# A change to a kernel

A Trainium2 kernel in Tile. Each change is traced through the code before it is run; then its result is given, and at the end why.

## The inputs

From the reference program:

~~~python
D_MODEL = 1024
BATCH = 1
SEQ = 256
DEPTH = 1
HEAD_DIM = 64
CONV_CH = 256
CONV_WIDTH = 31
N_Q_HEADS = 12
N_KV_HEADS = 4
Q_PER_KV = N_Q_HEADS // N_KV_HEADS
NSA_WIDTH = N_Q_HEADS * HEAD_DIM
MIX_WIDTH = CONV_CH + NSA_WIDTH
KV_WIDTH = N_KV_HEADS * HEAD_DIM
CMP_LEN = 32
CMP_STRIDE = 16
CMP_HIDDEN = 256
SEL_BLOCK = 64
SEL_TOPK = 8
WINDOW = 512
Q_BLOCK = 64
N_BRANCH = 3
FORCED_BONUS = 1000.0
D_FF = -(-8 * D_MODEL // (3 * 256)) * 256
IN_COLS = 2 * CONV_CH + NSA_WIDTH + 6 * KV_WIDTH + N_BRANCH * N_Q_HEADS
EPS = 1e-6
DEPTH_2 = 2
N_MIXERS = 2
N_RWKV_LAYERS = (DEPTH_2 + 1) // 2
N_DSA_LAYERS = DEPTH_2 // 2
N_META = 16
D_FF_2 = 2816
NORM_EPS = 1e-6
ROPE_DIM = HEAD_DIM // 4
ROPE_THETA = 500000.0
RWKV_HEADS = D_MODEL // HEAD_DIM
D_DECAY_LORA = 64
D_AAA_LORA = 64
D_GATE_LORA = 160
RWKV_LN_EPS = 64e-5
ATT_HEADS = D_MODEL // HEAD_DIM
ATT_KV_HEADS = 4
ATT_GROUP = ATT_HEADS // ATT_KV_HEADS
IDX_HEADS = 8
IDX_DIM = 64
TOPK_MAX = 256
Q_BLOCK_2 = 128
def setup_inputs(seed=0):
    out = dict(first_inputs(seed))
    for name, value in second_inputs(seed + 1).items():
        if name != "x":
            out[name + "_2"] = value
    return out
def setup_inputs(seed=0):
    import zlib
    import numpy as np
    out = dict(_drawn_inputs(seed))
    spreads = {}
    factors = {'conv_b': 3.152,
     'conv_ln_b': 4.774,
     'cmp_k_pe': 4.954,
     'rk_w1_2': 3.674,
     'rk_w2_2': 3.62,
     'rk_k_k_2': 3.376,
     'rk_lnx_g_2': 3.051,
     'rk_lnx_b_2': 2.901,
     'at_q_g_2': 8.0,
     'at_k_g_2': 8.0}
    for name, (base, spread) in spreads.items():
        noise = np.random.default_rng([zlib.crc32(name.encode()), seed]).standard_normal(out[name].shape)
        drawn = base * np.exp(spread * noise) if base else spread * noise
        out[name] = jnp.asarray(drawn.astype(out[name].dtype))
    for name, factor in factors.items():
        out[name] = (out[name] * factor).astype(out[name].dtype)
    return out
~~~

## The kernel

This version passes the check below. Parts that the changes do not touch are left out, as marked.

~~~python
import math
from contextlib import ExitStack
import numpy as np
import concourse.bass as bass
import concourse.tile as tile
from concourse import mybir
from concourse._compat import with_exitstack
F32 = mybir.dt.float32
F32R = mybir.dt.float32r
F16 = mybir.dt.float16
AF = mybir.ActivationFunctionType
OP = mybir.AluOpType
# ... lines 13 to 15 left out
SEQ = 256
# ... lines 17 to 23 left out
for _name, _w in [("attn_norm", 8), ("ffn_norm", 8), ("final_norm", 8),
# ... lines 25 to 27 left out
                  ("lnx_g", 8), ("lnx_b", 8), ("q_g", 1), ("k_g", 1),
# ... lines 29 to 34 left out
for _k, _group in enumerate([
        [("ident", 128), ("ones", 128), ("bones", 128)],
        [("dist", 384), ("cmpb", 360), ("slope", 180), ("qsl", 6)],
        [("smask", 128), ("reset", 272), ("comp", 128), ("mask4", 64), ("id2", 64), ("m8u", 64)],
        [("causal", 416), ("ropec", 272), ("ropes", 272), ("perm", 128), ("hones", 2)]]):
    _n = 0
    for _name, _w in _group:
        CST[_name] = (_k, _n, _w)
        _n += _w
    NCST.append(_n)
def alibi_slopes(n):
    def pow2(m):
        start = 2.0 ** (-8.0 / m)
        return [start ** (i + 1) for i in range(m)]
    c = 2 ** math.floor(math.log2(n))
    s = pow2(n) if c == n else pow2(c) + pow2(2 * c)[0::2][: n - c]
    return np.asarray(s, dtype=np.float32)
# ... lines 52 to 58 stand in the diff
        c[k][:, o:o + w] = v.reshape(128, w)
    put("ident", np.eye(128, dtype=np.float32))
    put("ones", np.ones((128, 128), np.float32))
    same = (p[:, None] // 64 == p[None, :] // 64).astype(np.float32)
    put("bones", same)
    dist = np.zeros((128, 384), np.float32)
    for off, qt, nk in ((0, 0, 128), (128, 1, 256)):
        d = (qt * 128 + p[:, None] - np.arange(nk)[None, :]).astype(np.float32)
        dist[:, off:off + nk] = np.where(d >= 0, d, np.float32(1e30))
    put("dist", dist)
    n = np.arange(15)
    cb = np.zeros((128, 2, 12, 15), np.float32)
    sl = np.zeros((128, 12, 15), np.float32)
    qsl = np.zeros((128, 6), np.float32)
    for qt in range(2):
        tq = qt * 128 + p
        dd = tq[:, None].astype(np.float32) - (n[None, :] * 16 + np.float32(15.5))
        ok = n[None, :] * 16 + 31 <= tq[:, None]
        for h in range(12):
            g, r = divmod(h, 3)
            b, t = g % 2, (g // 2) * 3 + r
            cb[:, qt, b * 6 + t] = np.where(ok, dd, np.float32(1e32))
# ... lines 81 to 85 left out
    ca = np.zeros((128, 416), np.float32)
# ... lines 87 to 89 left out
    inv = (np.float32(500000.0) ** (-np.arange(0, 16, 2, dtype=np.float32) / np.float32(16))).astype(np.float32)
    ang = np.arange(T2, dtype=np.float32)[None, :] * inv[:, None]
    rc = np.ones((128, T2), np.float32)
    rs = np.zeros((128, T2), np.float32)
    pm = np.zeros((128, 128), np.float32)
# ... lines 95 to 107 left out
    put("smask", np.where(t < 64, (s < t), (s <= t - 64)).astype(np.float32))
    m4 = np.zeros((128, 2, 2, 16), np.float32)
    for i in range(16):
        for b in (0, 32):
            m4[b + i, :, 0] = i < np.arange(16)
            m4[b + i, :, 1] = i <= np.arange(16)
    put("mask4", m4)
    q = np.arange(64)[None, :]
    put("id2", (p[:, None] % 64 == q).astype(np.float32))
    m8 = (p[:, None] % 64) // 8 == q // 8
    put("m8u", m8.astype(np.float32))
    r = np.ones((128, T2), np.float32)
    for c0, _ in CHUNKS:
        r[:, c0] = 0.0
    put("reset", r)
    cm = np.zeros((128, 8, 16), np.float32)
# ... lines 124 to 130 stand in the diff
@with_exitstack
def network(ctx: ExitStack, tc, A, out, phases, dbg_full):
    nc = tc.nc
    cons = ctx.enter_context(tc.tile_pool(name="cons", bufs=1))
    xp = ctx.enter_context(tc.tile_pool(name="xp", bufs=2))
    sm = ctx.enter_context(tc.tile_pool(name="sm", bufs=2))
    psp = ctx.enter_context(tc.tile_pool(name="psp", bufs=8, space=PSUM))
    H = cons.tile([128, 8, T2], F32, name="H")
    vec = cons.tile([128, NVEC], F32, name="vec")
    csts = {}
    def load_const(i, pool):
        csts[i] = pool.tile([128, NCST[i]], F32, name=f"cst{i}")
        nc.sync.dma_start(csts[i], A[f"cst{i}"])
# ... lines 144 to 146 left out
    epsr = cons.tile([128, 1], F32, name="epsr")
    nc.vector.memset(epsr, 64e-5)
    def V(name, i=0, n=1):
        o, w = VEC[name]
        return vec[:, o + i:o + i + n]
# ... lines 152 to 154 left out
    ident, ones, bones = C("ident"), C("ones"), C("bones")
    def ps_tile():
        return psp.tile([128, 512], F32, name="ps")
    def in_turn(items, every=1, lead=0):
        live, n = [], 0
        items = iter(items)
        more = True
        while more or live:
            if more and (n == 0 or (n >= lead and (n - lead) % every == 0)):
                g = next(items, None)
                more = g is not None
                if more:
                    live.extend(g if isinstance(g, tuple) else (g,))
            n += 1
            live = [g for g in live if next(g, live) is not live]
    W_ = {"n": 0, "raw": (2, 4)}
# ... lines 171 to 177 left out
    wp = [ctx.enter_context(tc.tile_pool(name="wp", bufs=3, reuse_waits="tile", side="right"))]
    def more_weights():
        W_["ctx"] = ExitStack()
        wp.append(W_["ctx"].enter_context(tc.tile_pool(name="wq", bufs=3, reuse_waits="tile", side="right")))
# ... lines 182 to 184 left out
    def weight_tiles(names=("raw", "whi", "wlo")):
        i = W_["n"] % len(wp)
        W_["n"] += 1
        return [wp[i].tile([128, 1024], F32 if name == "raw" else F32R, name=name,
                           bufs=W_["raw"][i] if name == "raw" else None) for name in names]
    def stream(src, parts=128):
        his, los = [], []
        for c in range(0, src.shape[-1], 1024):
            n = min(1024, src.shape[-1] - c)
            raw, hi, lo = (x[:parts, :n] for x in weight_tiles())
            nc.sync.dma_start(raw, src[:, c:c + n])
            split(hi, lo, raw)
            his.append(hi)
            los.append(lo)
        return Cols(his), Cols(los)
    def mm3(ps, whi, wlo, xhi, xlo, nk):
        for k in range(nk):
            nc.tensor.matmul(ps, whi(k), xhi(k), start=(k == 0), stop=False)
            nc.tensor.matmul(ps, whi(k), xlo(k), start=False, stop=False)
            nc.tensor.matmul(ps, wlo(k), xhi(k), start=False, stop=(k == nk - 1))
    def split(hi, lo, src):
        nc.scalar.activation(hi, src, AF.Copy)
        nc.vector.tensor_tensor(lo, src, hi.bitcast(F32), op=OP.subtract)
    class Stats:
# ... lines 209 to 215 left out
        def add(self, c, src, t, g=1.0):
            if c == 0:
                nc.scalar.activation(self.acc[:, t], src, AF.Square, scale=g)
            elif c < 7:
                sq = sm.tile([128, T2], F32, name="sq")[:, t]
# ... lines 221 to 250 left out
    class Prep:
        def __init__(self, g, t0, T):
            self.g, self.t0, self.T = g, t0, T
            self.xhi = xp.tile([128, 8, T2], F32R, name="xhi")
            self.xlo = xp.tile([128, 8, T2], F32R, name="xlo")
# ... lines 256 to 269 left out
    class FinalPrep:
        def __init__(self):
            self.T = T2
            self.xhi = xp.tile([128, 8, T2], F32R, name="xhi")
            self.xlo = xp.tile([128, 8, T2], F32R, name="xlo")
# ... lines 275 to 321 left out
    def add_out(o, ps, scale, t0, T, nxt):
        h = H[:, o, t0:t0 + T]
        nc.vector.scalar_tensor_tensor(h, ps, scale, h, op0=OP.mult, op1=OP.add)
        nxt.chunk(o)
    def project_out(w, kx, nxt, t0, T, ws=(), ahead=()):
        n = w.shape[0]
        cols = w.shape[2] // 8
        for u in range(n):
            hi, lo = ws[u] if u < len(ws) else stream(w[u])
            if u == n - 1:
                nxt.first = [stream(a) for a in ahead]
            for i in range(8 // n):
                ps = ps_tile()[:, :T]
                mm3(ps, lambda k: hi[:, k * cols + i * 128:k * cols + (i + 1) * 128],
                    lambda k: lo[:, k * cols + i * 128:k * cols + (i + 1) * 128],
                    lambda k: kx[k][0], lambda k: kx[k][1], len(kx))
                add_out(u * (8 // n) + i, ps, 1.0, t0, T, nxt)
    def ffn(prep, wgu, wd, scale, t0, mk_next):
        T = prep.T
        first = getattr(prep, "first", ())
        with tc.tile_pool(name="ffn", bufs=2, reuse_waits="tile") as fp:
# ... lines 343 to 362 left out
            nxt = mk_next()
# ... lines 364 to 370 left out
    def mixing1(prep, mk_next):
        T = SEQ
        with tc.tile_pool(name="m1", bufs=1, reuse_waits="tile") as mp, \
                tc.tile_pool(name="m1w", bufs=2, reuse_waits="tile") as wk:
# ... lines 375 to 380 left out
            gates = mp.tile([128, 2, 36], F32, name="gates")
# ... lines 382 to 404 left out
            def conv():
# ... lines 406 to 418 left out
                pm_ = ps_tile()[:, :T]
# ... lines 420 to 424 left out
                sq = wk.tile([128, 2, T], F32, name="csq", bufs=1)
# ... lines 426 to 462 left out
                w1 = [w.bitcast(F32) for i in range(2) for w in weight_tiles(("whi", "wlo"))]
# ... lines 464 to 495 left out
            def gate():
                ps = tile_z(*stream(A["wgate"]), 0, cols=36, m=36)
                yield
                gT = wk.tile([128, T], F32, name="kr")[:36]
                nc.vector.tensor_tensor(gT, ps, rs[:36], op=OP.mult)
                yield
                pg = ps_tile()[:, :72].rearrange("p (a b) -> p a b", a=2)
# ... lines 503 to 534 left out
            def cmp_branch(qt):
# ... lines 536 to 562 left out
                        w = xp.tile([128, 8, T2], F32R, name="xlo" if b else "xhi").bitcast(F32)
                        pcT.append(w[:15, :6, :T])
                for i in range(4):
                    pt = ps_tile()[:15, :384].rearrange("p (h q) -> p h q", h=3)
# ... lines 567 to 569 left out
            def head(t, b):
# ... lines 571 to 588 left out
                for qt in range(2):
                    for br in range(2):
                        nc.scalar.activation(sbs[qt][:, br], sbs[qt][:, br], AF.Exp, scale=-1.0,
                                             bias=st[:, 0, qt, br:br + 1], accum_out=st[:, 1, qt, br:br + 1])
# ... lines 593 to 634 left out
            nxt = mk_next()
# ... lines 636 to 638 left out
    def rwkv(prep, mk_next):
        T = T2
        with tc.tile_pool(name="rk", bufs=1, reuse_waits="tile") as rp, \
                tc.tile_pool(name="rkw", bufs=2, reuse_waits="tile") as wk:
            load_const(2, rp)
            kT = rp.tile([128, 8, T], F32, name="kT")
            kk = rp.tile([128, 8, T], F32, name="kk")
# ... lines 646 to 652 left out
            ws = [stream(A["wk"][j]) for j in range(6)]
            prep.finish()
            hn_ctx = ExitStack()
            hp = hn_ctx.enter_context(tc.tile_pool(name="rkh", bufs=2, reuse_waits="tile"))
# ... lines 657 to 659 left out
            def mixer(i, pool):
                nb = 1 if pool is hp else None
                xhi = pool.tile([128, 8, T], F32R, name="xhi", bufs=nb)
                xlo = pool.tile([128, 8, T], F32R, name="xlo", bufs=nb)
# ... lines 664 to 686 left out
            def lora(i, x, w):
# ... lines 688 to 690 left out
                split(wah[:, i], wal[:, i], tw)
            def lora2(j):
                w2 = rp.tile([64, 256], F32, name="w2")
                nc.sync.dma_start(w2, A["lora2"][j])
                w2h = rp.tile([64, 256], F32R, name="w2h", bufs=2)
                w2l = rp.tile([64, 256], F32R, name="w2l", bufs=2)
                split(w2h, w2l, w2)
                return w2h, w2l
            def glora(i, x):
                n = (128, 32)[i]
                ps = cols(stream(A["g1a" if i == 0 else "g1b"]), x, n, 0, n)
                tg = hp.tile([128, T], F32, name="tw", bufs=1)[:n]
                nc.scalar.activation(tg, ps, AF.Tanh, scale=0.5)
                nc.vector.tensor_scalar(tg, tg, 0.5, 0.5, op0=OP.mult, op1=OP.add)
                split(g1h[:n, i], g1l[:n, i], tg)
            pn = ps_tile()[:16, :T]
            comp = C("comp")
            sqs = []
            def key(j, ps):
                sq = hp.tile([128, T], F32, name="ksa", bufs=2)
                nc.scalar.activation(sq, ps, AF.Square, scale=V("k_k", j))
                nc.scalar.activation(kT[:, j], ps, AF.Copy)
                nc.scalar.activation(kk[:, j], ps, AF.Copy, scale=V("k_k", j))
                sqs.append(sq)
            def key_sum(j):
                nc.tensor.matmul(pn, comp[:, j * 16:(j + 1) * 16], sqs[j], start=(j == 0), stop=(j == 7))
            xk, chunk = mixer(2, xp)
            pss = [ps_tile()[:, :T] for j in range(4)]
            def shift(c):
                if c < 8:
                    nc.vector.scalar_tensor_tensor(hn[:, c, 1:], H[:, c], V("g01", c), prep.rs,
                                                   op0=OP.mult, op1=OP.mult)
                    eng = nc.gpsimd if c else nc.vector
                    eng.tensor_tensor(xx[:, c], hn[:, c, 0:T], hn[:, c, 1:], op=OP.subtract)
            with tc.manual_schedule(engines={mybir.EngineType.DVE}):
                shift(0)
                for c in range(8):
                    shift(c + 1)
                    chunk(c, nc.vector)
                    for j in range(4):
                        dense(pss[j], ws[j], xk, c, c + 1)
# ... lines 732 to 736 left out
            xw = mixed(1, xp)
            for j in range(4, 8):
                ps = cols(ws[j] if j < 6 else stream(A["wk"][j]), xk, 128)
                key_sum(j - 1)
                key(j, ps)
                if j == 5:
                    wl = stream(A["lora1"])
                    xa = mixed(4, hp)
            key_sum(7)
            rn = wk.tile([128, T], F32, name="ksq")[:16]
            nc.scalar.activation(rn, pn, AF.Sqrt)
            nc.vector.tensor_scalar(rn, rn, 1e-12, None, op0=OP.max)
            nc.vector.reciprocal(rn, rn)
            lora(0, xw, wl)
            xv = mixed(3, xp)
            lora(1, xa, wl)
            xg = mixed(5, hp)
            xr = mixed(0, xp)
            w2s = [lora2(0)]
# ... lines 756 to 775 stand in the diff
            A4 = rq.tile([128, 8, 2, 16], F32, name="A4")
            AR4 = rq.tile([128, 8, 2, 2, 16], F32, name="AR4")
            BK4 = rq.tile([128, 8, 2, 32], F32, name="BK4")
            V4 = rq.tile([128, 8, 16], F32, name="V4")
            ZF = rq.tile([128, 8, 2, 64], F32, name="ZF")
            nc.gpsimd.memset(AR4, 0.0)
            nc.gpsimd.memset(BK4, 0.0)
            sp_ = sctx.enter_context(tc.tile_pool(name="rks", bufs=2, reuse_waits="tile"))
            zs = []
            for i in range(4):
                z = sp_.tile([128, 2, 64], F32, name=f"Z{i}", bufs=1)
# ... lines 787 to 795 stand in the diff
                return ap[:, :256].rearrange("p (c t) -> p c t", c=4)
            def hsl(h):
                return slice(h * 64, (h + 1) * 64)
            def pair(j):
                w2h, w2l = w2s[j]
                ur = stream(A["wr"][j])
                sw, sa = full("sw"), full("sa")
                for i, s in enumerate((sw, sa)):
                    ps = ps_tile()[:, :T]
                    sl = slice(i * 128, (i + 1) * 128)
                    mm3(ps, lambda k: w2h[:, sl], lambda k: w2l[:, sl], lambda k: wah[:, i], lambda k: wal[:, i], 1)
                    nc.scalar.activation(s, ps, AF.Tanh, bias=half[:, i, j:j + 1], scale=0.5)
                kn, k_ = kk[:, j], kT[:, j]
# ... lines 809 to 811 left out
                for s in (sw, sa):
                    nc.vector.tensor_scalar(s, s, 0.5, 0.5, op0=OP.mult, op1=OP.add)
                lw, lp, W = full("lw"), full("lp"), full("W")
                nc.vector.tensor_tensor_scan(lw, C("reset"), sw, 0.0, op0=OP.mult, op1=OP.add)
                nc.gpsimd.tensor_tensor(lp, lw, sw, op=OP.subtract)
                yield
                dense(pr, ur, xr, 2, 4)
                wends = sp_.tile([128, 4], F32, name="wends", bufs=3)
                nc.scalar.activation(W, lw, AF.Exp, scale=ec)
                nc.scalar.activation(wends, lw[:, 63:256:64], AF.Exp, scale=ec)
                nc.scalar.activation(lp, lp, AF.Exp, scale=ec)
                Wi = lw
                nc.scalar.activation(Wi, lw, AF.Exp, scale=-ec)
                am = sw
                nc.vector.tensor_scalar(am, sa, 1.0, V("k_a", j), op0=OP.subtract, op1=OP.mult)
                pb = ps_tile()[:, :T]
                spread_to(pb, j, parts)
                nc.vector.tensor_tensor(kn, kn, pb, op=OP.mult)
                yield
                dense(pr, ur, xr, 4, 6)
                uv = stream(A["wv"][j])
                if j < 7:
                    w2s.append(lora2(j + 1))
                nc.vector.scalar_tensor_tensor(k_, am, 1.0, k_, op0=OP.add, op1=OP.mult)
# ... lines 836 to 838 left out
                AR = sp_.tile([128, 4, 2, 64], F32, name="AR", bufs=3)
                BK = sp_.tile([128, 4, 2, 64], F32, name="BK")
                nc.vector.scalar_tensor_tensor(AR[:, :, 0], c4(kn), -1.0, c4(lp), op0=OP.mult, op1=OP.mult)
                nc.vector.scalar_tensor_tensor(A4[:, j, 0], kn[:, 256:], -1.0, lp[:, 256:], op0=OP.mult,
# ... lines 843 to 849 left out
                nc.vector.tensor_tensor(A4[:, j, 1], pr[:, 256:], W[:, 256:], op=OP.mult)
                nc.vector.scalar_tensor_tensor(am, pr, V("r_k", j), k_, op0=OP.mult, op1=OP.mult)
                nc.gpsimd.tensor_tensor(BK4[:, j, 0, :16], kn[:, 256:], sa[:, 256:], op=OP.mult)
                nc.gpsimd.tensor_tensor(BK4[:, j, 1, :16], k_[:, 256:], Wi[:, 256:], op=OP.mult)
                yield
                dense(pv, uv, xv, 2, 4)
                GS = sp_.tile([128, 2, 4, 128], F32, name="GS", bufs=3)
                for h in range(2):
                    nc.gpsimd.tensor_copy(AR4[hsl(h), j, h], A4[hsl(h), j])
                    pg = ps_tile().rearrange("p (c t) -> p c t", c=4)
# ... lines 860 to 867 left out
                def values():
# ... lines 869 to 874 left out
                    pt = ps_tile()[:64, :]
# ... lines 876 to 882 left out
                pl = ps_tile()[:64, :].rearrange("p (h c t) -> p h c t", h=2, c=4)
# ... lines 884 to 898 left out
                pt = ps_tile()
# ... lines 900 to 917 left out
                px, pu = grid(), grid()
# ... lines 919 to 923 left out
                px = grid()
# ... lines 925 to 929 left out
                for step in range(3):
                    E = sp_.tile([128, 4, 64], F16, name="E")
                    pe = grid()
                    products(pe, (LI, X))
                    nc.vector.tensor_tensor(E, pe[:, 0], idc, op=OP.add)
                    yield
                    px = grid()
                    products(px, (Y, E), (E, Y))
                    nc.vector.tensor_tensor(XYf if step == 2 else XY, XY, px, op=OP.add)
                    yield
                Ef = sp_.tile([128, 4, 64], F32, name="Ef", bufs=1)
                XF = sp_.tile([64, 2, 4, 64], F32, name="XF", bufs=2)
                pe = grid()
                products(pe, (Lf, XYf[:, 0]))
                nc.vector.tensor_tensor(Ef, pe[:, 0], idc, op=OP.add)
                yield
                px = grid()
                products(px, (XYf[:, 1], Ef))
                for h in range(2):
                    nc.vector.tensor_tensor(XF[:, h], XYf[hsl(h), 0], px[hsl(h), 0], op=OP.add)
                yield
                Z = None
                for c in range(4):
                    prh = ps_tile()[:64, :128].rearrange("p (h i) -> p h i", h=2)
                    if c:
                        nc.tensor.matmul(prh, AR[:, c, 0], Z, start=True, stop=False)
                    for h in range(2):
                        nc.tensor.matmul(prh[:, h], GS[64:128, h, c, 0:64], SV[64:128, c, h], start=(c == 0),
                                         stop=(c == 0 or h == 1))
                    R = sp_.tile([64, 2, 64], F32, name="R")
                    nc.vector.tensor_copy(R, prh)
                    wend = wends[:, c:c + 1]
                    zn = ZF[:, j] if c == 3 else zs[2 * (j % 2) + c % 2]
                    if c:
                        zw = sp_.tile([128, 2, 64], F32, name="zw", bufs=1)
                        nc.scalar.activation(zw, Z, AF.Copy, scale=wend)
                    yield
                    psa = ps_tile()[:64, :128].rearrange("p (h i) -> p h i", h=2)
                    for h in range(2):
                        nc.tensor.matmul(psa[:, h], XF[:, h, c], R[:, h], start=True, stop=True)
                    nc.vector.tensor_copy(SV[0:64, c], psa)
# ... lines 971 to 974 left out
                    for h in range(2):
                        hs = hsl(h)
                        if c:
                            nc.vector.scalar_tensor_tensor(zn[hs, h], pz[hs], wend[hs], zw[hs, h],
                                                           op0=OP.mult, op1=OP.add)
                        else:
                            nc.vector.tensor_scalar(zn[hs, h], pz[hs], wend[hs], None, op0=OP.mult)
                    py = ps_tile()[:, :64]
                    if c:
                        nc.tensor.matmul(py, Z, AR[:, c, 1], start=True, stop=False)
                    for h in range(2):
                        nc.tensor.matmul(py[hsl(h)], SV[:, c, h], GS[:, h, c, 64:], start=(c == 0), stop=True)
                    nc.scalar.activation(kT[:, j, c * 64:(c + 1) * 64], py, AF.Copy)
                    Z = zn
                    yield
                done.append(j)
                y = kT[:, j, :256]
                pm_ = ps_tile()[:, :256]
                nc.tensor.matmul(pm_, bones, y, start=True, stop=True)
                nc.vector.scalar_tensor_tensor(y, pm_, -1.0 / 64, y, op0=OP.mult, op1=OP.add)
# ... lines 995 to 1036 stand in the diff
                    if lev < 2:
                        nc.scalar.activation(XU4[:, :, 16:], px[:, :, 16:], AF.Copy)
# ... lines 1039 to 1135 stand in the diff
        with tc.tile_pool(name="ds", bufs=1, reuse_waits="tile") as dp, \
                tc.tile_pool(name="dsw", bufs=2, reuse_waits="tile") as wk:
            load_const(3, dp)
            causal, rc, rsn, perm = C("causal"), C("ropec"), C("ropes"), C("perm")
            qi = dp.tile([128, 4, SEQ], F32, name="qi")
            ki = dp.tile([128, T], F32, name="ki")
            wi = dp.tile([128, 2, 8], F32, name="wi")
            kT = dp.tile([128, 2, T], F32, name="dk")
            qT = dp.tile([128, 8, SEQ], F32, name="dq")
            vtok = dp.tile([128, 3, 256], F32, name="dv")
            mask = dp.tile([128, 416], F32, name="dmask")
            qs = dp.tile([128, 2, 16], F32, name="qs")
            ngq = dp.tile([128, 1], F32, name="ngq")
            nc.vector.tensor_scalar(ngq, V("q_g"), -1.0, None, op0=OP.mult)
            ohi = dp.tile([128, 8, SEQ], F32R, name="dohi")
            olo = dp.tile([128, 8, SEQ], F32R, name="dolo")
            def tile_z(hi, lo, c0, stride, m, t0):
                ps = ps_tile()[:m, :T - t0]
                mm3(ps, lambda k: hi[:, k * stride + c0:k * stride + c0 + m],
                    lambda k: lo[:, k * stride + c0:k * stride + c0 + m],
                    lambda k: prep.xhi[:, k, t0:], lambda k: prep.xlo[:, k, t0:], 8)
                return ps
            def rope(dst, x, p, t0):
# ... lines 1159 to 1161 left out
                t1 = wk.tile([128, T], F32, name="rp")[:p, :n]
                nc.gpsimd.tensor_tensor(t1, x, rc[:p, t0:], op=OP.mult)
                t2 = wk.tile([128, T], F32, name="rq")[:p, :n]
                nc.vector.tensor_tensor(t2, pp, rsn[:p, t0:], op=OP.mult)
                nc.gpsimd.tensor_tensor(dst, t1, t2, op=OP.add)
            def index_keys():
                hi, lo = stream(A["dwi"])
                ps = tile_z(hi, lo, 0, 72, 72, 0)
                yield
                kw_ = wk.tile([72, T], F32, name="kiw", bufs=1)
# ... lines 1172 to 1176 left out
                for qt in range(2):
                    nc.tensor.transpose(pw[:, qt], kw_[64:72, META + qt * 128:META + (qt + 1) * 128],
                                        ident[64:72, 64:72])
                nc.vector.tensor_scalar(wi, pw, float(8 ** -0.5 * 64 ** -0.5), None, op0=OP.mult)
            units = {}
            def unit(name, t):
                if t % 2 == 0:
                    units[name] = stream(A[name][t // 2] if len(A[name].shape) == 3 else A[name])
                return units[name]
            def index_query(t):
# ... lines 1187 to 1189 left out
                x = wk.tile([128, SEQ], F32, name="x", bufs=3)
# ... lines 1191 to 1193 left out
            def select(qt):
# ... lines 1195 to 1198 left out
                sc = wk.tile([128, T], F32, name="isc")[:, :nk]
# ... lines 1200 to 1221 left out
            def key(i):
# ... lines 1223 to 1227 left out
                sq = wk.tile([128, T], F32, name="dsq")
# ... lines 1229 to 1254 left out
            def query(t):
# ... lines 1256 to 1262 left out
                sq = wk.tile([128, SEQ], F32, name="qsq")
# ... lines 1264 to 1276 left out
            def head(t, b):
# ... lines 1278 to 1291 left out
                for qt, (off, nk) in enumerate(qts):
                    nc.scalar.activation(sb[:, off:off + nk], sb[:, off:off + nk], AF.Exp, scale=-1.0,
                                         bias=st[:, qt:qt + 1], accum_out=st[:, 2 + qt:3 + qt])
# ... lines 1295 to 1332 left out
            nxt = mk_next()
# ... lines 1334 to 1353 left out
    if first:
        raw, whi, wlo = (Cols(x) for x in zip(weight_tiles(), weight_tiles()))
# ... lines 1356 to 1378 left out
def pack_cols(w, unit):
    k, n = w.shape
    return np.ascontiguousarray(w.reshape(k // 128, 128, n // unit, unit).transpose(2, 1, 0, 3)
                                .reshape(n // unit, 128, (k // 128) * unit))
def chan(v):
    return v.reshape(-1, 128).T
def pack(I):
    A = {}
    x, meta = I["x"][0], I["meta_2"]
    A["hx"] = np.ascontiguousarray(np.concatenate([meta, x], 0).T.reshape(8, 128, T2).transpose(1, 0, 2))
    vec = np.zeros((128, NVEC), np.float32)
# ... lines 1390 to 1398 left out
    put("conv_b", I["conv_b"][0].reshape(2, 128).T)
    put("ln_g", I["conv_ln_g"][0].reshape(2, 128).T)
    put("ln_b", I["conv_ln_b"][0].reshape(2, 128).T)
    put("conv_w", I["conv_w"][0].reshape(31, 2, 128).transpose(2, 1, 0).reshape(128, 62))
    put("mix", chan(I["rk_mix_2"][0]))
    for n, k in (("w0", "rk_w0_2"), ("a0", "rk_a0_2"), ("k_k", "rk_k_k_2"), ("k_a", "rk_k_a_2"),
                 ("lnx_g", "rk_lnx_g_2"), ("lnx_b", "rk_lnx_b_2")):
        put(n, chan(I[k][0]))
    put("r_k", chan(I["rk_r_k_2"][0].reshape(1024)))
    put("q_g", np.concatenate([I["at_q_g_2"][0]] * 2)[:, None])
    put("k_g", np.concatenate([I["at_k_g_2"][0]] * 2)[:, None])
    for n in "kv":
        put("pe_" + n, I[f"cmp_{n}_pe"][0].reshape(16, 128).T)
        w1 = I[f"cmp_{n}_w1"][0].reshape(16, 128, 256).transpose(1, 0, 2)
        A["w1" + n] = np.ascontiguousarray(w1.reshape(128, 4, 1024).transpose(1, 0, 2))
    w2k = I["cmp_k_w2"][0].reshape(2, 128, 64)
    put("w2k", np.concatenate([w2k, w2k], 2).transpose(1, 0, 2).reshape(128, 256))
    put("w2v", I["cmp_v_w2"][0].reshape(2, 128, 64).transpose(1, 0, 2).reshape(128, 128))
    A["vec"] = vec
    cst, A["esel"] = constants()
    for i, c in enumerate(cst):
        A[f"cst{i}"] = c
    w = I["w_in"][0]
    qcols = w[:, 512:1280].reshape(1024, 2, 2, 3, 64).transpose(0, 1, 3, 2, 4).reshape(1024, 768)
# ... lines 1423 to 1426 left out
    v2 = np.concatenate([vs, vw], 1).reshape(2, 4, 128, 512).transpose(0, 2, 1, 3).reshape(2, 128, 2048)
    A["win"] = np.ascontiguousarray(np.concatenate([np.stack(units), v2, pack_cols(qcols, 256)], 0))
    wg = w[:, 2816:2852].reshape(1024, 2, 2, 3, 3).transpose(0, 4, 2, 1, 3).reshape(1024, 36)
    A["wgate"] = pack_cols(wg, 36)[0]
    wo = I["w_out"][0]
    nsa = wo[256:].reshape(2, 2, 3, 64, 1024).transpose(0, 2, 1, 3, 4).reshape(768, 1024)
    A["wout"] = pack_cols(np.concatenate([wo[:256], nsa], 0), 256)
    f2i, f2o = I["ffn_w_in_2"], I["ffn_w_out_2"]
    gus = [I["w_gate_up"][0], f2i[0, 0], f2i[0, 1], f2i[1, 0], f2i[1, 1]]
    ds = [I["w_down"][0], f2o[0, 0], f2o[0, 1], f2o[1, 0], f2o[1, 1]]
    for i in range(5):
        A[f"wgu{i}"] = np.ascontiguousarray(
            gus[i].reshape(8, 128, 2, NF, 128).transpose(3, 1, 0, 2, 4).reshape(NF, 128, 2048))
# ... lines 1440 to 1445 stand in the diff
    l2 = np.stack([I["rk_w2_2"][0], I["rk_a2_2"][0]], 1).reshape(64, 2, 8, 128)
    A["lora2"] = np.ascontiguousarray(l2.transpose(2, 0, 1, 3).reshape(8, 64, 256))
    g2 = np.zeros((2, 128, 1024), np.float32)
    g2[0] = I["rk_g2_2"][0][:128]
    g2[1, :32] = I["rk_g2_2"][0][128:]
    A["g2"] = g2
    w = I["at_w_in_2"][0]
    q = w[:, :1024].reshape(1024, 2, 2, 4, 64).transpose(0, 1, 3, 2, 4).reshape(1024, 1024)
    A["dq"] = pack_cols(q, 256)
    A["dk"] = pack_cols(w[:, 1024:1280], 256)[0]
    A["dv"] = pack_cols(w[:, 1280:1536], 256)[0]
    A["dqi"] = pack_cols(w[:, 1536:2048], 256)
    A["dwi"] = pack_cols(w[:, 2048:2120], 72)[0]
    wo = I["at_w_o_2"][0].reshape(2, 2, 4, 64, 1024).transpose(0, 2, 1, 3, 4).reshape(1024, 1024)
    A["dwo"] = pack_cols(wo, 256)
    return A
def build(arrays, phases=(0, 8), dbg_full=False):
    import concourse.bacc as bacc
    nc = bacc.Bacc("TRN2", target_bir_lowering=False, num_devices=1)
    args = {n: nc.dram_tensor("in_" + n, a.shape, F32, kind="ExternalInput").ap() for n, a in arrays.items()}
# ... lines 1466 to 1469 left out
def kernel(**inputs):
    from concourse.bass_utils import run_bass_kernel_spmd
# ... lines 1472 to 1475 left out
    return np.ascontiguousarray(o.transpose(2, 1, 0).reshape(1, SEQ, D))
~~~

## The check

Each version is built for the chip and then run in the instruction-level simulator with its race detector on. The run must end, and the outputs must be finite and agree with the reference within bounds. A version can fail by a data race, a semaphore race, a deadlock, NaN or inf, wrong values, a read of memory that it has not written, or a refusal by the build. The simulator fills memory that was never written with NaN and refuses most reads of bytes that still belong to an earlier tile. Tile gives a tile its slot at its first write; tiles of one tag take their slots in the order in which the code first writes them, while other ready work may be reordered; a deadlock over slots is found when the kernel is built.

## Change 1, to the kernel above

~~~diff
--- before.py
+++ after.py
@@ -52,7 +52,7 @@
 SLOPES = alibi_slopes(12)
 def constants():
     c = [np.zeros((128, n), np.float32) for n in NCST]
-    e = np.zeros((16, 1024), np.float32)
+    e = np.zeros((48, 1024), np.float32)
     p = np.arange(128)
     def put(name, v):
         k, o, w = CST[name]
@@ -124,7 +124,7 @@
     for j in range(8):
         for h in range(2):
             cm[h * 64:(h + 1) * 64, j, 2 * j + h] = 1.0
-            e[2 * j + h, j * 128 + h * 64:j * 128 + (h + 1) * 64] = 1.0
+            e[2 * j + h::32, j * 128 + h * 64:j * 128 + (h + 1) * 64] = 1.0
     put("comp", cm)
     put("hones", same[:, ::64])
     return c, e
@@ -756,20 +756,22 @@
             for i in range(2):
                 glora(i, xg)
             def spread(x, p):
-                parts = p.tile([16, 2, T], F32R, name="parts", bufs=1)[:, :, :x.shape[-1]]
-                split(parts[:, 0], parts[:, 1], x)
+                n = x.shape[-1]
+                parts = p.tile([48, n], F32R, name=f"parts{n}", bufs=1)
+                nc.gpsimd.memset(parts.bitcast(F32), 0.0)
+                nc.scalar.activation(parts[0:16], x, AF.Copy)
+                nc.vector.tensor_tensor(parts[32:48], x, parts[0:16].bitcast(F32), op=OP.subtract)
                 return parts
             def spread_to(ps, j, parts):
-                for i in range(2):
-                    nc.tensor.matmul(ps, esel[:, j * 128:(j + 1) * 128], parts[:, i], start=(i == 0), stop=(i == 1))
+                nc.tensor.matmul(ps, esel[:, j * 128:(j + 1) * 128], parts, start=True, stop=True)
             hn_ctx.close()
             fewer_weights()
             ec = -math.exp(-0.5)
             smask, mask4, id2, m8 = C("smask"), C("mask4"), C("id2"), C("m8u")
             sctx = ExitStack()
             rq = sctx.enter_context(tc.tile_pool(name="rq", bufs=1, reuse_waits="tile"))
-            esel = rq.tile([16, 1024], F32R, name="esel")
-            raw = weight_tiles(["raw"])[0][:16]
+            esel = rq.tile([48, 1024], F32R, name="esel")
+            raw = weight_tiles(["raw"])[0][:48]
             nc.sync.dma_start(raw, A["esel"])
             nc.scalar.activation(esel, raw, AF.Copy)
             parts = spread(rn, rp)
@@ -787,9 +789,8 @@
                 nc.gpsimd.memset(z, 0.0)
                 zs.append(z)
             nc.gpsimd.memset(ZF, 0.0)
-            pvr = ps_tile()[:16, :256]
-            pv4 = {}
-            done, summed = [], []
+            pvr = {}
+            done, summed, gated, normed = [], [], [], []
             def full(name):
                 return sp_.tile([128, T], F32, name=name)
             def c4(ap):
@@ -995,42 +996,43 @@
                 sq = wk.tile([128, T], F32, name="ksq")[:, :256]
                 nc.scalar.activation(sq, y, AF.Square)
                 yield
-                nc.tensor.matmul(pvr, comp[:, j * 16:(j + 1) * 16], sq, start=(j == 0), stop=(j == 7))
+                if j % 4 == 0:
+                    pvr[j // 4] = ps_tile()[:16, :256]
+                nc.tensor.matmul(pvr[j // 4], comp[:, j * 16:(j + 1) * 16], sq, start=(j % 4 == 0), stop=(j % 4 == 3))
                 summed.append(j)
-            def tail():
-                GS4 = rq.tile([64, 8, 64], F32, name="GS4")
+            def tail(g):
+                js = slice(4 * g, 4 * g + 4)
+                GS4 = rq.tile([64, 4, 64], F32, name="GS4")
                 GH = GS4.rearrange("p j (h x t) -> p (j h) x t", h=2, x=2)
-                XU4 = rq.tile([16, 16, 32], F32, name="XU4")
-                L4 = rq.tile([16, 16, 16], F32, name="L4")
-                SV4 = sp_.tile([128, 2, 4, 128], F32, name="GS", bufs=3)[:64].rearrange("p a b c -> p (a b c)")
+                XU4 = rq.tile([16, 8, 32], F32, name="XU4")
+                L4 = rq.tile([16, 8, 16], F32, name="L4")
+                SV4 = rq.tile([64, 8, 64], F32, name="SV4")
                 nc.gpsimd.memset(SV4, 0.0)
-                SV4 = SV4.rearrange("p (j i) -> p j i", j=16)
-                pg = ps_tile()[:64, :].rearrange("p (j x) -> p j x", j=8)
+                pg = ps_tile()[:64, :256].rearrange("p (j x) -> p j x", j=4)
+                for j in range(4):
+                    nc.tensor.matmul(pg[:, j], BK4[:, 4 * g + j], AR4[:, 4 * g + j], start=True, stop=True)
+                nc.vector.tensor_tensor(GS4, pg, mask4[:64, None, :].to_broadcast([64, 4, 64]), op=OP.mult)
+                pt = ps_tile()[:16, :]
+                for j in range(4):
+                    nc.tensor.transpose(pt[:, j * 128:(j + 1) * 128], V4[:, 4 * g + j], ident)
+                nc.scalar.activation(SV4[32:48], pt.rearrange("p (j i) -> p j i", j=8), AF.Copy)
+                yield
+                pl = ps_tile()[:16, :128].rearrange("p (j t) -> p j t", j=8)
                 for j in range(8):
-                    nc.tensor.matmul(pg[:, j], BK4[:, j], AR4[:, j], start=True, stop=True)
-                nc.vector.tensor_tensor(GS4, pg, mask4[:64, None, :].to_broadcast([64, 8, 64]), op=OP.mult)
-                for i in range(2):
-                    pt = ps_tile()[:16, :]
-                    for j in range(4):
-                        nc.tensor.transpose(pt[:, j * 128:(j + 1) * 128], V4[:, 4 * i + j], ident)
-                    nc.scalar.activation(SV4[32:48, 8 * i:8 * i + 8], pt.rearrange("p (j i) -> p j i", j=8), AF.Copy)
-                yield
-                pl = ps_tile()[:16, :256].rearrange("p (j t) -> p j t", j=16)
-                for j in range(16):
                     nc.tensor.transpose(pl[:, j], GH[0:16, j, 0], ident[:16, :16])
                 nc.scalar.activation(L4, pl, AF.Copy)
                 nc.gpsimd.tensor_copy(XU4[:, :, 16:], GH[0:16, :, 0])
                 nc.vector.tensor_tensor(XU4[:, :, 0:16], GH[0:16, :, 0],
-                                        ident[:16, None, :16].to_broadcast([16, 16, 16]), op=OP.add)
+                                        ident[:16, None, :16].to_broadcast([16, 8, 16]), op=OP.add)
                 yield
                 for lev in range(4):
                     a, b = (0 if lev else 16), (32 if lev < 2 else 16)
-                    px = ps_tile()[:16, :].rearrange("p (j t) -> p j t", j=16)
-                    for j in range(16):
+                    px = ps_tile()[:16, :256].rearrange("p (j t) -> p j t", j=8)
+                    for j in range(8):
                         nc.tensor.matmul(px[:, j, a:b], L4[:, j], XU4[:, j, a:b], start=True, stop=True)
                     if lev < 3:
-                        pl = ps_tile()[:16, :256].rearrange("p (j t) -> p j t", j=16)
-                        for j in range(16):
+                        pl = ps_tile()[:16, :128].rearrange("p (j t) -> p j t", j=8)
+                        for j in range(8):
                             nc.tensor.matmul(pl[:, j], XU4[:, j, 16:], L4[:, j], start=True, stop=True)
                     if lev:
                         nc.vector.tensor_tensor(XU4[:, :, 0:16], XU4[:, :, 0:16], px[:, :, 0:16], op=OP.add)
@@ -1039,97 +1041,121 @@
                     if lev < 3:
                         nc.vector.tensor_copy(L4, pl)
                     yield
-                while len(done) < 8:
+                while len(done) < 4 * g + 4:
                     yield
-                R4 = sp_.tile([128, 2, 4, 128], F32, name="GS", bufs=3)[:16].rearrange("p a b c -> p (a b c)")
-                R4 = R4.rearrange("p (j i) -> p j i", j=16)
-                for i in range(2):
-                    prh = ps_tile()[:16, :].rearrange("p (j i) -> p j i", j=8)
-                    for jj in range(4):
-                        j = 4 * i + jj
-                        nc.tensor.matmul(prh[:, 2 * jj:2 * jj + 2], A4[:, j, 0], ZF[:, j], start=True, stop=False)
-                        for h in range(2):
-                            nc.tensor.matmul(prh[:, 2 * jj + h], GH[32:64, 2 * j + h, 0], SV4[32:64, 2 * j + h],
-                                             start=False, stop=(h == 1))
-                    nc.vector.tensor_copy(R4[:, 8 * i:8 * i + 8], prh)
-                yield
-                for i in range(2):
-                    psa = ps_tile()[:16, :].rearrange("p (j i) -> p j i", j=8)
-                    for j in range(8):
-                        nc.tensor.matmul(psa[:, j], XU4[:, 8 * i + j, 0:16], R4[:, 8 * i + j], start=True, stop=True)
-                    nc.vector.tensor_copy(SV4[0:16, 8 * i:8 * i + 8], psa)
-                yield
-                py = ps_tile()[:, :128].rearrange("p (j t) -> p j t", j=8)
+                R4 = rq.tile([16, 8, 64], F32, name="R4")
+                prh = ps_tile()[:16, :].rearrange("p (j i) -> p j i", j=8)
+                for jj in range(4):
+                    nc.tensor.matmul(prh[:, 2 * jj:2 * jj + 2], A4[:, 4 * g + jj, 0], ZF[:, 4 * g + jj],
+                                     start=True, stop=False)
+                    for h in range(2):
+                        j = 2 * jj + h
+                        nc.tensor.matmul(prh[:, j], GH[32:64, j, 0], SV4[32:64, j], start=False, stop=(h == 1))
+                nc.vector.tensor_copy(R4, prh)
+                yield
+                psa = ps_tile()[:16, :].rearrange("p (j i) -> p j i", j=8)
                 for j in range(8):
-                    nc.tensor.matmul(py[:, j], ZF[:, j], A4[:, j, 1], start=True, stop=False)
+                    nc.tensor.matmul(psa[:, j], XU4[:, j, 0:16], R4[:, j], start=True, stop=True)
+                nc.vector.tensor_copy(SV4[0:16], psa)
+                yield
+                py = ps_tile()[:, :64].rearrange("p (j t) -> p j t", j=4)
+                for j in range(4):
+                    nc.tensor.matmul(py[:, j], ZF[:, 4 * g + j], A4[:, 4 * g + j, 1], start=True, stop=False)
                     for h in range(2):
                         nc.tensor.matmul(py[hsl(h), j], SV4[:, 2 * j + h], GH[:, 2 * j + h, 1], start=False, stop=True)
-                y4 = kT[:, :, 256:]
-                ys = sp_.tile([128, 8, 16], F32, name="ys", bufs=1)
+                ys = rq.tile([128, 4, 16], F32, name="ys")
                 nc.scalar.activation(ys, py, AF.Copy)
                 yield
-                pm_ = ps_tile()[:, :128].rearrange("p (j t) -> p j t", j=8)
+                y4 = kT[:, js, 256:]
+                pm_ = ps_tile()[:, :64].rearrange("p (j t) -> p j t", j=4)
                 nc.tensor.matmul(pm_, bones, ys, start=True, stop=True)
                 nc.vector.scalar_tensor_tensor(y4, pm_, -1.0 / 64, ys, op0=OP.mult, op1=OP.add)
                 nc.scalar.activation(ys, y4, AF.Square)
                 yield
-                pv4[0] = ps_tile()[:16, :16]
-                for j in range(8):
-                    nc.tensor.matmul(pv4[0], comp[:, j * 16:(j + 1) * 16], ys[:, j], start=(j == 0), stop=(j == 7))
+                pv4 = ps_tile()[:16, :16]
+                for j in range(4):
+                    jc = 4 * g + j
+                    nc.tensor.matmul(pv4, comp[:, jc * 16:(jc + 1) * 16], ys[:, j], start=(j == 0), stop=(j == 3))
+                parts = spread_norm(pv4, 16)
+                yield
+                pb = ps_tile()[:, :64].rearrange("p (j t) -> p j t", j=4)
+                for j in range(4):
+                    spread_to(pb[:, j], 4 * g + j, parts)
+                def each(name):
+                    return V(name, 4 * g, 4)[:, :, None].to_broadcast([128, 4, 16])
+                nc.vector.tensor_tensor(y4, y4, pb, op=OP.mult)
+                nc.vector.tensor_tensor(y4, y4, each("lnx_g"), op=OP.mult)
+                nc.vector.tensor_tensor(y4, y4, each("lnx_b"), op=OP.add)
+                nc.vector.tensor_tensor(y4, y4, kk[:, js, 256:], op=OP.add)
+                normed.append(g)
+            def spread_norm(ps, n):
+                rv = wk.tile([128, T], F32, name="ksq")[:16, :n]
+                nc.scalar.activation(rv, ps, AF.Sqrt, bias=epsr[:16], scale=1.0 / 64)
+                nc.vector.reciprocal(rv, rv)
+                return spread(rv, rq)
+            def norms(g):
+                while len(summed) < 4 * g + 4:
+                    yield
+                parts = spread_norm(pvr[g], 256)
+                yield
+                for j in range(4 * g, 4 * g + 4):
+                    pb = ps_tile()[:, :256]
+                    spread_to(pb, j, parts)
+                    y = kT[:, j, :256]
+                    nc.vector.tensor_tensor(y, y, pb, op=OP.mult)
+                    nc.scalar.activation(y, y, AF.Identity, scale=V("lnx_g", j), bias=V("lnx_b", j))
+                    nc.gpsimd.tensor_tensor(y, y, kk[:, j, :256], op=OP.add)
+                    yield
+                normed.append(g)
             def gates():
                 gw = [stream(A["g2"][i]) for i in range(2)]
                 n_of = (128, 32)
-                gT.append(xp.tile([128, 8, T], F32R, name="xhi").bitcast(F32))
+                gT = xp.tile([128, 8, T], F32R, name="xhi").bitcast(F32)
                 for j in range(8):
                     pg = ps_tile()[:, :T]
                     mm3(pg, lambda k: gw[k][0][:n_of[k], j * 128:(j + 1) * 128],
                         lambda k: gw[k][1][:n_of[k], j * 128:(j + 1) * 128],
                         lambda k: g1h[:n_of[k], k], lambda k: g1l[:n_of[k], k], 2)
-                    nc.scalar.activation(gT[0][:, j], pg, AF.Copy)
+                    nc.scalar.activation(gT[:, j], pg, AF.Copy)
+                    gated.append(gT[:, j])
                     yield
-            def spread_norm(ps, n):
-                rv = wk.tile([128, T], F32, name="ksq")[:16, :n]
-                nc.scalar.activation(rv, ps, AF.Sqrt, bias=epsr[:16], scale=1.0 / 64)
-                nc.vector.reciprocal(rv, rv)
-                return spread(rv, rp)
-            def norms():
-                while len(summed) < 8:
+            def outputs(g):
+                while normed.count(g) < 2 or len(gated) < 4 * g + 4:
                     yield
-                parts = spread_norm(pvr, 256)
-                for i, name in enumerate(("xhi", "xlo")):
-                    oT.append(xp.tile([128, 8, T], F32R, name=name))
-                yield
-                for j in range(8):
-                    pb = ps_tile()[:, :256]
-                    spread_to(pb, j, parts)
-                    yn = full("sw")[:, :256]
-                    nc.vector.tensor_tensor(yn, kT[:, j, :256], pb, op=OP.mult)
-                    nc.scalar.activation(yn, yn, AF.Identity, scale=V("lnx_g", j), bias=V("lnx_b", j))
-                    nc.gpsimd.tensor_tensor(yn, yn, kk[:, j, :256], op=OP.add)
-                    nc.vector.tensor_tensor(yn, yn, gT[0][:, j, :256], op=OP.mult)
-                    split(oT[0][:, j, :256], oT[1][:, j, :256], yn)
+                if g == 0:
+                    oT.extend(xp.tile([128, 8, T], F32R, name=name) for name in ("xhi", "xlo"))
+                for j in range(4 * g, 4 * g + 4):
+                    yn = wk.tile([128, T], F32, name="ksq")
+                    nc.vector.tensor_tensor(yn, kT[:, j], gated[j], op=OP.mult)
+                    split(oT[0][:, j], oT[1][:, j], yn)
                     yield
-            gT, oT = [], []
-            in_turn([pair(j) for j in range(8)] + [(tail(), gates(), norms())], every=9, lead=7)
-            parts = spread_norm(pv4[0], 16)
-            pb = ps_tile()[:, :128].rearrange("p (j t) -> p j t", j=8)
-            for j in range(8):
-                spread_to(pb[:, j], j, parts)
-            yn = sp_.tile([128, 8, 16], F32, name="ys", bufs=1)
-            def each(name):
-                return V(name, 0, 8)[:, :, None].to_broadcast([128, 8, 16])
-            nc.vector.tensor_tensor(yn, kT[:, :, 256:], pb, op=OP.mult)
-            nc.vector.tensor_tensor(yn, yn, each("lnx_g"), op=OP.mult)
-            nc.vector.tensor_tensor(yn, yn, each("lnx_b"), op=OP.add)
-            nc.vector.tensor_tensor(yn, yn, kk[:, :, 256:], op=OP.add)
-            nc.vector.tensor_tensor(yn, yn, gT[0][:, :, 256:], op=OP.mult)
-            ohi, olo = oT
-            split(ohi[:, :, 256:], olo[:, :, 256:], yn)
-            ws = [stream(A["wo"][j]) for j in range(3)]
+            def project(g, u, w, nxt=None):
+                for i in range(2):
+                    o = 2 * u + i
+                    ps = ps_tile()[:, :T]
+                    dense4 = [slice(i * 512 + k * 128, i * 512 + (k + 1) * 128) for k in range(4)]
+                    mm3(ps, lambda k: w[0][:, dense4[k]], lambda k: w[1][:, dense4[k]],
+                        lambda k: oT[0][:, 4 * g + k], lambda k: oT[1][:, 4 * g + k], 4)
+                    if nxt:
+                        add_out(o, ps, 1.0, 0, T, nxt)
+                    else:
+                        nc.vector.tensor_tensor(H[:, o], H[:, o], ps, op=OP.add)
+            def first_half():
+                yield from outputs(0)
+                for u in range(4):
+                    project(0, u, stream(A["wo"][0, u]))
+                    yield
+            oT = []
+            in_turn([pair(j) for j in range(6)] + [(pair(6), tail(0), norms(0)), pair(7)]
+                    + [(tail(1), gates(), norms(1), first_half())], every=9, lead=7)
+            for _ in outputs(1):
+                pass
+            ws = [stream(A["wo"][1, u]) for u in range(2)]
             sctx.close()
             more_weights()
             nxt = mk_next()
-            project_out(A["wo"], [(ohi[:, k], olo[:, k]) for k in range(8)], nxt, 0, T, ws)
+            for u in range(4):
+                project(1, u, ws[u] if u < 2 else stream(A["wo"][1, u]), nxt)
         return nxt
     def dsa(prep, mk_next):
         T = T2
@@ -1440,6 +1466,7 @@
         A[f"wd{i}"] = pack_cols(ds[i], 128)
     for n in "rkvo":
         A["w" + n] = pack_cols(I[f"rk_w_{n}_2"][0], 128)
+    A["wo"] = np.ascontiguousarray(A["wo"].reshape(4, 2, 128, 2, 512).transpose(3, 0, 2, 1, 4).reshape(2, 4, 128, 1024))
     A["lora1"] = pack_cols(np.concatenate([I["rk_w1_2"][0], I["rk_a1_2"][0]], 1), 128)[0]
     A["g1a"] = pack_cols(I["rk_g1_2"][0][:, :128], 128)[0]
     A["g1b"] = pack_cols(I["rk_g1_2"][0][:, 128:], 32)[0]
~~~

### Trace

1. The hunks, in order.
- `e` grows to `[48, 1024]`.
- The selector ones go to rows `2j+h` and `2j+h+32`.
- `spread` builds a `[48, n]` F32R tile, tag `parts{n}`, with a GpSimd memset, hi at 0:16 and lo at 32:48. `spread_to` becomes one matmul. `esel` and `raw` take 48 partitions.
- `pvr` becomes a dict of two PSUM tiles; lists `gated` and `normed` are added.
- `pvr[j // 4]` accumulates four pairs. `tail(g)` handles half the heads; `GS4`, `XU4`, `L4` shrink, and `SV4` moves to `rq`.
- `R4` and `ys` move to `rq`. New generators: `norms(g)`, `outputs(g)`, `project`, `first_half`. New `in_turn` list. `H` takes two additions.
- `wo` is repacked as `[2, 4, 128, 1024]`.

2. Selector and `spread`. For `2j+h` in 0..15, the slice `[2j+h::32]` on 48 rows gives rows r and r+32, at most 47. Rows 16:32 of `esel` are zero, and rows 16:32 of `parts` are zeroed by the memset, so no NaN enters. The matmul contracts 48 partitions from partition 0 on both operands and gives hi + lo.
`tensor_tensor(parts[32:48], x, parts[0:16]...)` has both inputs at partition 0 (`rn`, `rv` are `[:16]`); only the output starts at 32, a quadrant start. The Trainium skill, "VectorE: DVE Perf Modes", restricts the start partitions of the two SBUF inputs, and these agree.
Is `memset(parts.bitcast(F32), 0.0)` acceptable for bytes read by an F32R matmul? The Trainium skill does not say; the step stays open.

3. `wo` layout. `pack_cols(w,128)` gives `[o=8, p, k*128+c]`. The reshape gives `(u, i, p, g, 512)` with o = 2u+i and k = 4g+kk. The transpose gives `(g, u, p, i, 512)`. `project` reads column `i*512 + k*128` against `oT[:, 4g+k]` for output `2u+i`, which matches. `dense4` is used inside `mm3` in the same trip, so the lambdas bind correctly.

4. Launch times. With `lead=7, every=9`, items start at n = 0, 7, 16, 25, 34, 43, 52 (`pair(6), tail(0), norms(0)`), 61 (`pair(7)`), 70 (last tuple). `pair(j)` has three printed yields before `GS`, three in the `step` loop, two more, at least two per `c` trip, and more in left-out lines. So a pair lasts well over 18 turns, and `GS` with `bufs=3` suggests three pairs in flight.

5. What does `tail(g)` read at its start? `BK4`, `AR4` and `V4` for pairs 4g..4g+3, with no wait on `done`. `tail(0)` at n=52 follows pair 3's start (25) by 27 turns. `tail(1)` at n=70 follows pair 7's start (61) by 9 turns, which is the spacing of the old `tail()` with the same `every` and `lead`. `AR4` is written after the fourth printed yield, inside 9 turns. The `V4` write lies in left-out lines; the distance to it is unchanged.
`ZF`, `kT[:, js, 256:]` and the `kk` tail columns are read after `len(done) >= 4g+4`. `done` fills in pair order, since all pairs have equal length.

6. Reuse of `rq` tags (`bufs=1`) by `tail(0)` and `tail(1)`. `tail(0)` runs 2 + 4 yields (n=52..57). By then pair 3 is 33 turns old; if not yet done it finishes within a few turns. Six more yields end `tail(0)` near n=64..68. `tail(1)` first writes `GS4`, `SV4` at n=70. If `tail(0)` still held `GS4` then, `tail(1)`'s `tensor_tensor(GS4, ...)` would wait on readers written later. The last `GH`/`SV4` read is the `py` step, two turns after the wait ends, so pair 3 must finish before about n=67, i.e. last under 42 turns. With `GS` at three slots and 9-turn spacing, a pair holds `GS` for under about 27 turns, so it ends earlier. `parts16` and `parts256` are separate tags, so `tail` and `norms` do not share a slot. `norms(0)` reads `parts256` over four turns, long before `norms(1)`.

7. PSUM groups. `pvr[0]` is opened by `start=(j % 4 == 0)` at the end of pair 0 and closed at j=3. Each `ps_tile` has its own bank, so no other `start` clears its bits. Only columns of `comp` for heads 8g..8g+7 are non-zero, so the other 8 rows hold 0. Then `Sqrt(0 + 64e-5)` has a finite reciprocal (39.5), and `esel` columns for those j ignore these rows. The same holds for `pv4`. In `prh`, each jj starts, accumulates and stops before the next `start=True`; `py` follows the same order.
Bank pressure: `pvr[0]` is held from the end of pair 0 until `norms(0)` reads it at n=52 or shortly after. `pvr[1]` opens at the end of pair 4, at 34 plus the pair length, about n=60 or later. At most a short overlap occurs; otherwise one long-lived bank, as before.

8. The `xp` tags, two slots each. `xhi`/`xlo` order: `xk`, `xw`, `xv`, `xr`, then `gT` (xhi), then `oT`. `gT` needs one of `xv`/`xr` released; both are read last early in pair 7. `outputs(0)` allocates `oT` once `len(gated) >= 4`, i.e. at n=73, since `gates()` precedes `first_half()` in each turn. `dense(pv, uv, xv, 2, 4)` comes after the fourth printed yield of pair 7, around n=65..67, so both tiles' readers are already written. `gT` and `oT[0]` then fill both `xhi` slots until `mk_next()`. `gT` is released after `outputs(1)`. The next `Prep` takes that slot while `oT[0]` is still read by `project(1, ...)`; its `xlo` takes the second `xlo` slot. Two slots suffice.

9. Weight slots after `fewer_weights()`: three each of `whi`/`wlo`. `gw` holds two through n=77. `first_half` writes four outputs at n=73..76, then streams `wo[0,0]` at n=77 into the third slot; `gates()` wrote its last matmuls earlier in that turn. `wo[0,1]` at n=78 reuses a `gw` slot whose readers are all written. After the loop only two `ws` are held.

10. `ksq` (two slots in `wk`): each of `sq`, `rv`, `yn` has its readers written in the same turn, except `sq` across one yield. One pair at a time is at that point, and other users release at once, so no cycle forms.

11. Values. `H` gets the g=0 half at n≥77. Its rwkv readers in `shift` came far earlier. `add_out` with `nxt.chunk(o)` runs only on the second half, when `H[:, o]` is complete. `outputs(1)` runs after `in_turn`, with `normed.count(1) == 2` and 8 gates. The order norm, scale, bias, `+kk`, `×gate` is preserved.

12. Space. `rq` gains `SV4` 2048, `R4` 2048, `ys` 256, `parts256` 1024, `parts16` 64 bytes, and loses 1024 + 1024 + 512. `rp`'s `parts` drops from 2176 to 1088; `sp_` loses `ys` 512. Net growth is about 1.3 KiB; the total cannot be formed from the printed lines.

13. Weighing. No printed line gives a certain fault. Possible ones, by order met: refusal of the F32-view memset or of 1.3 KiB more SBUF, then a slot deadlock. The riskiest new access is the matmul over `parts[16:32]`, closed by `nc.gpsimd.memset(parts.bitcast(F32), 0.0)`. The forecast is a pass.

Verdict before the run: it passes the check (chance of passing: 66 in 100).

### Result

The version passed the check.

## Why change 1 passed

A near version deadlocked:

~~~text
DeadlockException: Deadlock detected!
Tile parts_11411 (needed by I-11412, InstMemset from kernel.py::760) is waiting for a slot of tag 'parts' (without tag= or offset=, a tile's tag is its name) of pool 'rq' (bufs=1); all of that tag's slots are held by parts_11370.
Tile whi_11647 (needed by I-11650, InstActivation from kernel.py::206) is waiting for a slot of tag 'whi' (without tag= or offset=, a tile's tag is its name) of pool 'wp' (bufs=3); all of that tag's slots are held by whi_11451, whi_11457, whi_11591.
[cut]
~~~

From that version to this one:

~~~diff
--- before.py
+++ after.py
@@ -757,5 +757,6 @@
                 glora(i, xg)
             def spread(x, p):
-                parts = p.tile([48, T], F32R, name="parts", bufs=1)[:, :x.shape[-1]]
+                n = x.shape[-1]
+                parts = p.tile([48, n], F32R, name=f"parts{n}", bufs=1)
                 nc.gpsimd.memset(parts.bitcast(F32), 0.0)
                 nc.scalar.activation(parts[0:16], x, AF.Copy)
~~~

The tightest place is the single slot behind `spread` in pool `rq`. `spread_norm` calls `spread(rv, rq)` from `tail(g)` with 16 columns and from `norms(g)` with 256. `in_turn` runs both generators together. `norms(g)` holds its tile across four `spread_to(pb, j, parts)` turns.

The rule comes from the message: without `tag=` or `offset=`, a tile's tag is its name, and with bufs=1 a new tile of the same tag and pool waits until the holder is released. `name=f"parts{n}"` gives the two callers separate tags, so each slot passes only from group 0 to group 1 of the same generator.

The near version wrote `name="parts", bufs=1`, so one slot served both callers. Its message shows I-11412, the memset of parts_11411, waiting for the slot held by parts_11370. The message does not name the callers. Likely the holder is the tile of `norms`, with reads written in later turns, and the waiter is the tile of `tail`. The `whi` wait is likely downstream; the cut text hides the cycle.

The kernel before the change also shared the name `parts`, in `rp`. There the 16-column spread was written after `in_turn`, behind every read in `norms()`.

The pass settles nothing about the chip (not run).

The trace in hindsight. Step 6 decided it: "`parts16` and `parts256` are separate tags".

Step 1 lists `project` among the new generators, which is false: it contains no `yield`.

Step 4, "three in the `step` loop", is false: each of its three trips has two printed yields, so six.

Step 5, "`AR4` is written after the fourth printed yield", is false: three printed yields precede that copy.

Step 6, "Six more yields", is false: five yields follow the wait on `done` in `tail(g)`.

Step 8, "comes after the fourth printed yield", is false: `dense(pv, uv, xv, 2, 4)` follows the third.

Step 8, "are read last early in pair 7", is borne out by the printed lines for `xr` alone: `pr` is finished before the third printed yield. `xv` is read on after it, and its last read is not printed.

The pass settles, for the check only, the memset through the F32 view (step 2) and the 1280 added bytes (step 12). Steps 4 to 8 guessed pair lengths from left-out yields.

To carry over. When a change makes two generators interleaved by `in_turn` call one helper that allocates a `bufs=1` tile, check whether they share a tag. If they do, check that the first tile's last read is written before the second tile's first write.
